# A change to a kernel

A Trainium2 kernel in Tile. Each change is traced through the code before it is run; then its result is given, and at the end why.

## The inputs

From the reference program:

~~~python
D_MODEL = 1024
BATCH = 1
SEQ = 4096
DEPTH = 1
CTX_LEN = 256
GRID_W = 64
D_HYENA = D_MODEL // 2
D_RNN = D_MODEL // 2
D_MIX = D_HYENA + D_RNN
RNN_HEADS = 8
RNN_BLOCK = D_RNN // RNN_HEADS
D_IN = 4 * D_HYENA + 2 * D_RNN
HYENA_SHORT = 3
RNN_CONV = 4
FILTER_EMB = 33
FILTER_BANDS = (FILTER_EMB - 1) // 2
FILTER_HIDDEN = 64
FILTER_TARGET = 1e-2
FAST_DECAY = 0.3
SLOW_DECAY = 1.5
RG_C = 8.0
EPS = 1e-6
kernel_name = "hyena_rglru_hybrid_dit_block"
~~~

The reference program's inputs, by name, type and shape:

~~~text
x: float32 [1, 4096, 1024]
c: float32 [1, 1024]
ctx: float32 [1, 256, 1024]
c_ctx: float32 [1024]
w_mod: float32 [1, 1024, 3072]
b_mod: float32 [1, 3072]
norm_g: float32 [1, 1024]
w_in: float32 [1, 1024, 3072]
hy_conv_w: float32 [1, 3, 1536]
hy_conv_b: float32 [1, 1536]
f_w1: float32 [1, 33, 64]
f_b1: float32 [1, 64]
f_w2: float32 [1, 64, 64]
f_b2: float32 [1, 64]
f_w3: float32 [1, 64, 64]
f_b3: float32 [1, 64]
f_w4: float32 [1, 64, 1024]
f_freq: float32 [1, 3, 64]
hy_bias: float32 [1, 512]
rg_conv_w: float32 [1, 4, 512]
rg_conv_b: float32 [1, 512]
rg_wa: float32 [1, 2, 8, 64, 64]
rg_ba: float32 [1, 2, 512]
rg_wx: float32 [1, 2, 8, 64, 64]
rg_bx: float32 [1, 2, 512]
rg_lam: float32 [1, 2, 512]
br_norm_h: float32 [1, 512]
br_norm_r: float32 [1, 512]
w_out: float32 [1, 1024, 1024]
final_g: float32 [1024]
~~~

## The kernel

This version passes the check below. Parts that the changes do not touch are left out, as marked.

~~~python
import itertools
import math
from contextlib import ExitStack
import numpy as np
import concourse.bass as bass
import concourse.tile as tile
from concourse import mybir
F32 = mybir.dt.float32
F16 = mybir.dt.float16
I32 = mybir.dt.int32
BF16 = mybir.dt.bfloat16
AF = mybir.ActivationFunctionType
OP = mybir.AluOpType
PSUM = bass.MemoryType.PSUM
DRAM = bass.MemoryType.DRAM
AX = mybir.AxisListType
T = 4096
TC = 256
D = 1024
NB = 4
WB = 12
FFT = 1.75
INV = 1.65
LAG = 3
DC = (1, 2, 4, 5, 5)
CT = 5
ML = 1
MK = 1
FS = 10
RQ = 1
OD = 7
OP1 = (0, 0)
RL = 8
IZ = 3
OP2 = 1
OP3 = 2
PW = ()
IA = (1, 1)
FL = (2, 3)
SIDE = 64
FG = 2
OX = (0, 0, 0, 0, 0, 0, 2, 0)
ET = mybir.EngineType
MS = ()
XS = ((1, 2), (1, 2))
PB = {"mm": 3, "fa": 2, "fb": 2, "sm": 1}
FD = 4.95
XK = ((6, 9), (1, 6))
NX = 11
D0 = (8, 11, 12, 13, 14, 16, 17, 17)
WO = (9, 13, 16)
SEQ = [(2, "zr"), (2, "x0"), (1, "x0"), (1, "zr"), (0, "x0"), (0, "zh"), (0, "zr"), (2, "zh"), (1, "zh")]
XL = [(6, "zr"), (5, "zr"), (4, "zr"), (3, "zr"), (2, "zr"), (1, "x0"), (0, "x0"), (2, "zh")]
DS = (1, 4, 7, 7, 9, 9, 10)
DA = ((11, 12, 14, 15, 15), (3, 4, 4, 6, 6), (0, 3, 5, 6, 8))
EPS = 1e-6
MAGIC = 1.5 * 2.0 ** 23
INV2PI = 1.0 / (2.0 * math.pi)
C1 = 6.28125
C2 = 2.0 * math.pi - 6.28125
PI_IN = 3.1415925
COLS = {"x0": 0, "x1": 4, "v": 8, "zh": 12, "xr": 16, "zr": 20}
def split16(a):
    hi = a.astype(np.float16)
    lo = (a - hi.astype(np.float64)).astype(np.float16)
    return hi, lo
def tables():
    f32 = np.float32
    t = {}
    quarter = D // 4
    omega = (1.0 / (f32(10000.0) ** (np.arange(quarter, dtype=f32) / f32(quarter)))).astype(f32)
    ang = (np.arange(64, dtype=f32)[:, None] * omega[None, :]).astype(f32)
    t["t_pos"] = np.concatenate([np.sin(ang), np.cos(ang)], axis=1).astype(f32)
    pos = np.arange(T, dtype=f32)
    tt = np.linspace(0.0, 1.0, T, dtype=f32)
    w = (f32(2.0 * math.pi) * pos / f32(T)).astype(f32)
    f = np.linspace(1e-4, 15, 16, dtype=f32)
    fw = (f[None, :] * w[:, None]).astype(f32)
    z = np.concatenate([tt[:, None], np.cos(fw), -np.sin(fw)], axis=1).astype(f32)
    n2 = np.arange(64)[:, None]
    j = np.arange(64)[None, :]
    pf = (64 * j + n2).reshape(-1)
    pb = (T - 64 * j - n2).reshape(-1)
    t["t_z"] = np.ascontiguousarray(np.concatenate([z[pf[:2048]], z[pf[2048:]]], axis=1).T)
    dec = np.zeros((128, 64), f32)
    dec[:64] = -tt[pf].reshape(64, 64).T
    db = np.where(pb == T, f32(-1e4), -tt[np.minimum(pb, T - 1)]).astype(f32)
    dec[64:] = db.reshape(64, 64).T
    t["t_dec"] = dec
    delta = np.abs(np.linspace(math.log(1e-2) / 1.5, math.log(1e-2) / 0.3, 512, dtype=f32))
# ... lines 91 to 142 left out
    return t
def bcast(ap, n=128):
    return bass.AP(tensor=ap.tensor, offset=ap.offset, ap=[[0, n]] + [list(p) for p in ap.ap])
class K:
    def __init__(self, tc, a, out, dbg=None):
        self.tc, self.nc, self.a, self.out, self.dbg = tc, tc.nc, a, out, dbg or {}
    def mm(self, out, lhsT, rhs, start, stop):
        self.nc.tensor.matmul(out, lhsT, rhs, start=start, stop=stop)
    def mms(self, out, lhsT, rhs, start, stop):
        with self.tc.high_priority(offset=-SIDE):
            self.mm(out, lhsT, rhs, start, stop)
    def pow2(self, pool, sumsq, m, q, tag, bufs=3):
        nc = self.nc
        h = pool.tile([128, 1], I32, name="p2h_" + tag, bufs=bufs)
        nc.vector.tensor_scalar(h, sumsq.bitcast(I32), 24, None, op0=OP.logical_shift_right)
        s = pool.tile([128, 1], I32, name="p2s_" + tag, bufs=bufs)
        nc.vector.tensor_scalar(s, h, -8388608.0, (m + 189) * 8388608.0, op0=OP.mult, op1=OP.add)
        r = pool.tile([128, 1], I32, name="p2r_" + tag, bufs=bufs)
        nc.vector.tensor_scalar(r, h, 8388608.0, (65 - m + q) * 8388608.0, op0=OP.mult, op1=OP.add)
        return s.bitcast(F32), r.bitcast(F32)
    def total(self, pool, psum, part, tag, bufs=2):
        pb = pool.tile([128, 1], BF16, name="p2b_" + tag, bufs=bufs)
        self.nc.vector.tensor_copy(pb, part)
        ps = psum.tile([128, 512], F32, name="sm", tag="sm", bufs=PB["sm"])
        self.mms(ps[:, :1], self.onesb, pb, True, True)
        t = pool.tile([128, 1], F32, name="p2t_" + tag, bufs=bufs)
        self.nc.vector.tensor_copy(t, ps[:, :1])
        return t
    def build(self):
        tc = self.tc
        with ExitStack() as es:
            self.dram = es.enter_context(tc.tile_pool(name="dram", bufs=1, space=DRAM))
            self.cp = es.enter_context(tc.tile_pool(name="cp", bufs=1))
            self.ps = es.enter_context(tc.tile_pool(name="ps", bufs=1, space=PSUM))
            dr = lambda n, s, d=F32: self.dram.tile(s, d, name=n)
            self.s1D = dr("s1D", [2, D])
            self.gD = dr("gD", [1, D])
            self.XD = [dr(f"XD{i}", [128, 2, 8, 512], F16) for i in range(6)]
            self.uD = [dr(f"uD{b}", [128, T]) for b in range(NB)]
            self.VuD = dr("VuD", [128, NB, 64, 256], F16)
# ... lines 183 to 191 left out
            self.wp = es.enter_context(tc.tile_pool(name="wp", bufs=1))
            self.xp_ = es.enter_context(tc.tile_pool(name="xq", bufs=1))
# ... lines 194 to 201 left out
    def pst(self, tag, bufs, shape=(128, 512)):
        return self.ps.tile(list(shape), F32, name=tag, tag=tag, bufs=PB[tag])
    def pull(self, gen, n=100000):
        for _ in range(n):
            if next(gen, "end") == "end":
                return
    def consts(self):
        nc, a, cp = self.nc, self.a, self.cp
        self.ident = cp.tile([128, 128], F32, name="ident")
        nc.scalar.dma_start(self.ident, a["t_id"])
        self.ones = cp.tile([128, 128], F32, name="ones")
        nc.vector.memset(self.ones, 1.0)
        self.onesb = cp.tile([128, 128], BF16, name="onesb")
        nc.vector.memset(self.onesb, 1.0)
        self.col = cp.tile([128, 110], F32, name="col")
        self.sT = cp.tile([128, 2, 8], F32, name="sT")
        self.usq = cp.tile([128, NB, 8], F32, name="usq")
        self.shl = cp.tile([128, 2, 8, 2], F16, name="shl")
        self.smax = cp.tile([128, 2], F32, name="smax")
        self.kp = cp.tile([128, 8], F32, name="kp")
        self.km = cp.tile([128, 8], F32, name="km")
        self.cs = cp.tile([128, NB], F32, name="cs")
        self.rrr = cp.tile([128, 32], F32, name="rrr")
        self.su = [None] * NB
    def ccol(self, i):
        return self.col[:, i:i + 1]
    def columns(self, pool):
        nc, a = self.nc, self.a
        rows = pool.tile([126, 128], F32, name="rows")
        nc.sync.dma_start(rows, a["rows"])
        ps = self.pst("sm", 1)
        nc.tensor.transpose(ps[:, :126], rows, self.ident[:126, :126])
        nc.scalar.activation(self.sT, ps[:, :16].rearrange("p (s k) -> p s k", s=2), AF.Silu)
        nc.vector.tensor_copy(self.col, ps[:, 16:126])
    def tap_sums(self):
        v, c = self.nc.vector, self.col
        self.sums = []
        for n, b, first in ((3, 12, 0), (4, NB, 48)):
            t = self.cp.tile([128, n + 1, b], F32, name=f"sums{n}")
# ... lines 241 to 245 left out
            if n == 4:
                v.tensor_add(t[:, n], t[:, n], tap(2))
            self.sums.append(t)
    def tap_scales(self, pool, name, j, es, be):
        nc = self.nc
        r = name == "xr"
        n, b, first = (4, NB, 48) if r else (3, 12, 0)
        k = j if r else COLS[name] + j
        bias = self.ccol((64 if r else 36) + k)
        sw = pool.tile([128, 4], F32, name="sw", bufs=WB + 4)
        nc.vector.tensor_scalar(sw[:, :n], self.col[:, first:first + b * n].rearrange("p (q b) -> p b q", b=b)[:, k, :],
                                es, None, op0=OP.mult)
        g = pool.tile([128, 5], F32, name="sg5", bufs=WB + 4)
        nc.vector.tensor_scalar(g[:, :n + 1], self.sums[int(r)].rearrange("p q b -> p b q")[:, k, :], be, bias,
                                op0=OP.mult, op1=OP.add)
        return sw, g
    def rsqrt(self, pool, ms, n, tag):
        v = self.nc.vector
        y = pool.tile([128, n], I32, name="rq_" + tag, bufs=2)
        v.tensor_scalar(y, ms.bitcast(I32), -0.5, 1597463007.0, op0=OP.mult, op1=OP.add)
        y = y.bitcast(F32)
        t = pool.tile([128, n], F32, name="rt_" + tag, bufs=2)
# ... lines 268 to 275 left out
    def mod(self, pool, ml, xp, part):
        nc, a, cp = self.nc, self.a, self.cp
        N = 256
        wm = []
        def load(ch):
            w = pool.tile([128, 8, N], F32, name="wm", bufs=4)
            for h in range(2):
                nc.sync.dma_start(w[:, 4 * h:4 * h + 4], a["w_mod"][4 * part + ch, :, 4 * h:4 * h + 4])
            wm.append(w)
        if part == 1:
            s1 = xp.tile([128, D], F32, name="s1", bufs=1)
            gr = pool.tile([2, D], F32, name="gr", bufs=1)
            nc.scalar.dma_start(gr, bcast(a["norm_g"][0], 2))
        else:
            sh32 = pool.tile([128, 8, 2], F32, name="sh32", bufs=1)
        bm = ml.tile([2, D], F32, name="bm", bufs=1)
# ... lines 292 to 295 left out
        for ch in range(5):
            if ch and part == 1:
                pb = self.pst("mm", 3)
                self.mm(pb[:, :N], self.ident[:2, 0:1].to_broadcast([2, 128]), mr, True, True)
                nc.vector.tensor_copy(s1[:, cs], pb[:, :N])
            elif ch:
                pt = self.pst("sm", 1)
# ... lines 303 to 312 left out
            mr = pool.tile([2, N], F32, name="mr", bufs=2)
            nc.vector.tensor_add(mr, ps[:2, :N], bm[:, cs])
            if part == 1:
                nc.vector.scalar_tensor_tensor(mr, mr, 1.0, gr[:, cs], op0=OP.add, op1=OP.mult)
                nc.scalar.dma_start(self.s1D[:, cs], mr)
        if part == 1:
            junk = pool.tile([128, D], F32, name="gr", bufs=1)
            self.s1, self.sx, self.rsx = s1, *self.xscale(junk, s1, 0)
            self.at(1, lambda: self.xmax(junk, 0))
            return
        q = cp.tile([128, 1], F32, name="shq")
        nc.scalar.activation(self.shl[:, 0], sh32, AF.Square, accum_out=q)
        t = self.total(cp, self.ps, q, "sh")
        s, self.rsh = self.pow2(cp, t, 15, 0, "sh", 1)
        nc.vector.tensor_scalar(self.shl[:, 0], sh32, s, None, op0=OP.mult)
        nc.vector.scalar_tensor_tensor(self.shl[:, 1], sh32, s, self.shl[:, 0], op0=OP.mult, op1=OP.subtract)
    def gate_gen(self):
        nc, a = self.nc, self.a
        for ch in range(8):
            c0 = 2048 + 128 * ch
            h = slice(128 * (ch % 2), 128 * (ch % 2) + 128)
            w = self.wp.tile([128, 8, 128], F32, name="wr", bufs=1)
            nc.sync.dma_start(w, a["w_mod"][8 + ch // 2, :, :, h])
            ps = self.pst("sm", 1)
            for k in range(8):
                self.mms(ps[:1, :128], self.sT[:, 0:1, k], w[:, k, :], k == 0, k == 7)
            bm = self.wp.tile([1, 128], F32, name="gb", bufs=1)
            nc.scalar.dma_start(bm, a["b_mod"][:, c0:c0 + 128])
            nc.vector.tensor_add(bm, ps[:1, :128], bm)
            nc.scalar.dma_start(self.gD[:, 128 * ch:128 * ch + 128], bm)
            yield
    def xscale(self, junk, s1, which):
        nc = self.nc
        q = self.cp.tile([128, 1], F32, name=f"s1q{which}")
        nc.scalar.activation(junk, s1, AF.Square, accum_out=q)
        sx, rsx = self.pow2(self.cp, q, 10, 0, f"sx{which}", 1)
        f = self.cp.tile([128, 2], F32, name=f"sxf{which}")
        for k, v in ((0, 1.0 / D), (1, EPS)):
            nc.vector.tensor_scalar(f[:, k:k + 1], rsx, rsx, v, op0=OP.mult, op1=OP.mult)
        return f, rsx
    def xmax(self, sq, which):
        self.nc.vector.tensor_reduce(self.smax[:, which:which + 1], sq, axis=AX.X, op=OP.max)
    def xload(self, pool, src, pos, xts=None, rp=None, lag=0):
        nc = self.nc
        xts = xts or [pool.tile([128, D], F32, name="xt", bufs=2) for k in range(2)]
        ss = pool.tile([128, 2], F32, name="ss", bufs=2)
        if pos is not None:
            q = nc.scalar if rp is not None or RQ else nc.sync
            rp = pool.tile([128, 2, 512], F32, name="rp", bufs=1) if rp is None else rp
            t = self.a["t_pos"]
            for h in range(2):
                q.dma_start(rp[64 * h:64 * h + 64], bass.AP(
                    tensor=t.tensor, offset=t.offset + 512 * (2 * pos + h), ap=[[0, 64], [1024, 2], [1, 512]]))
        for k in range(2):
            xt = xts[k]
            nc.sync.dma_start(xt, src[128 * k:128 * k + 128])
            if pos is not None:
                self.padd(xt[:, :512], xt[:, :512], rp[:, k])
                self.padd(xt[:, 512:], xt[:, 512:], self.cpos)
        def squares():
            with ExitStack() as es:
                if lag and IA[0]:
                    es.enter_context(self.tc.issue_after(self.eva))
                for k in range(2):
                    xh = pool.tile([128, D], F16, name="xh", bufs=2)
                    nc.scalar.activation(xh, xts[k], AF.Square, accum_out=ss[:, k:k + 1])
        if lag:
            self.at(lag, squares)
        else:
            squares()
        return xts, ss
    def xsplit(self, pool, xr, s1, sx, dsts, late=False):
        if late:
            with self.tc.issue_after(self.evd):
                self.xsplit(pool, xr, s1, sx, dsts)
            return
        nc = self.nc
        xts, ss = xr
        nc.vector.tensor_scalar(ss, ss, sx[:, 0:1], sx[:, 1:2], op0=OP.mult, op1=OP.add)
        rr = self.rsqrt(pool, ss, 2, "x")
        for k in range(2):
            xt = xts[k]
            nc.vector.scalar_tensor_tensor(xt, xt, rr[:, k:k + 1], s1, op0=OP.mult, op1=OP.mult)
            xh = pool.tile([128, D], F16, name="xh", bufs=2)
            nc.scalar.activation(xh, xt, AF.Copy)
            xl = pool.tile([128, D], F16, name="xlo", bufs=2)
            nc.gpsimd.tensor_sub(xl, xt, xh)
            nc.sync.dma_start_transpose(dsts[k][:, 0], xh)
            nc.sync.dma_start_transpose(dsts[k][:, 1], xl)
    def padd(self, out, x, y):
        self.nc.gpsimd.tensor_add(out, x, y)
    def pmul(self, out, x, y):
        self.nc.gpsimd.tensor_mul(out, x, y)
    def wprep(self, name, j, raw=None):
        nc, a, pool = self.nc, self.a, self.wp
        early = raw is not None
        if not early:
            raw = pool.tile([128, 8, 128], F32, name="wr", bufs=1)
            nc.sync.dma_start(raw, a["w_in"][COLS[name] + j])
        self.wn += 1
        wh = pool.tile([128, 2, 8, 128], F16, name="wh" if self.wn % 12 < 8 else "wz", bufs=8 if self.wn % 12 < 8 else 4)
        part = pool.tile([128, 1], F32, name="wq", bufs=WB)
        nc.scalar.activation(wh[:, 0], raw, AF.Square, accum_out=part)
        w = [wh, None, None, None, None, None]
        yield w
        t = self.total(pool, self.ps, part, "w", WB)
        s, rs = self.pow2(pool, t, 15, 0, "w", WB)
        nc.scalar.activation(wh[:, 0], raw, AF.Copy, scale=s)
        if name in PW and early:
            nc.scalar.activation(raw, raw, AF.Copy, scale=s)
            nc.gpsimd.tensor_sub(wh[:, 1], raw, wh[:, 0])
        else:
            nc.vector.scalar_tensor_tensor(wh[:, 1], raw, s, wh[:, 0], op0=OP.mult, op1=OP.subtract)
        es = pool.tile([128, 2], F32, name="es", bufs=WB)
# ... lines 427 to 435 left out
        be = pool.tile([128, 2], F32, name="be", bufs=WB)
        nc.vector.tensor_scalar(be, ps[:, :2], rs, self.rsh, op0=OP.mult, op1=OP.mult)
        w[2] = be
        if name in ("x0", "x1", "v", "xr"):
            w[5] = self.tap_scales(pool, name, j, es[:, 0:1], be[:, 0:1])
        yield w
    def inproj(self, w, xs):
        ps = self.pst("mm", 3)
        c = 0
        for x in xs:
            n = x.shape[-1]
            i = 0
            for k in range(8):
                for (wi, xi) in ((0, 0), (0, 1), (1, 0)):
                    self.mm(ps[:, c:c + n], w[0][:, wi, k, :], x[:, xi, k, :], i == 0, i == 23)
                    i += 1
            c += n
        return ps
    def conv(self, pool, tag, ps, w, h, i, last, halo, t, b, n=512):
# ... lines 455 to 471 left out
        halo = pool.tile([128, h], F32, name="ha" + tag, bufs=2)
        nc.scalar.activation(halo, t[:, b + n:b + n + h], AF.Identity, bias=g[:, h:h + 1])
        return halo
    def conv_down(self, pool, tag, ps, w, i, halo):
        nc = self.nc
        sw, g = w
        t = pool.tile([128, 514], F32, name="cva", bufs=2)
# ... lines 479 to 486 left out
        if i:
            halo = pool.tile([128, 2], F32, name="ha" + tag, bufs=2)
# ... lines 489 to 491 left out
        return t[:, 2 - z:e], 512 * i + 1 - z, e - 2 + z, halo
    def at(self, d, f):
        self.todo.setdefault(self.step + d, []).append(f)
    def tick(self):
        for f in self.todo.pop(self.step, []):
            f()
        self.step += 1
    def prep(self, W, nm, d=1, **k):
        g = self.wprep(*nm, **k)
        W[nm] = next(g)
        self.at(d, lambda: next(g))
        self.at(2 * d, lambda: next(g))
    def xtile(self):
        return self.xp_.tile([128, 2, 8, 512], F16, name="X", bufs=2)
    def pass_a(self):
        tc, nc, a = self.tc, self.nc, self.a
        with ExitStack() as es, ExitStack() as right:
            ap = es.enter_context(tc.tile_pool(name="ap", bufs=1))
            hy = es.enter_context(tc.tile_pool(name="hy", bufs=1))
            names = [("xr", j) for j in range(NB)] + [(n, j) for j in range(NB) for n in ("x1", "v")]
            W = {}
            self.wn = -1
            X = self.xtile()
            dst = lambda X, t: [X[:, :, :, 128 * (t + k):128 * (t + k) + 128] for k in range(2)]
            tok = lambda t0: a["x"][0, 128 * t0:128 * t0 + 256]
            ml_ = tc.tile_pool(name="ml", bufs=1, side="right")
            ml = ml_.__enter__()
            sp_ = tc.tile_pool(name="start", bufs=1)
            sp = sp_.__enter__()
            if True:
                self.columns(sp)
                self.tap_sums()
                m = self.mod(sp, ml, ap, 1)
                next(m)
                self.cpos = ap.tile([128, 512], F32, name="cpos")
                for h in range(2):
                    nc.scalar.dma_start(self.cpos[64 * h:64 * h + 64], a["t_pos"])
                xt = [hy.tile([128, 1028], F32, name="xc", bufs=4)[:, :D] for k in range(3)]
                xr = [self.xload(ap, tok(0), 0, xt[:2], xt[2].rearrange("p (k c) -> p k c", k=2)),
                      self.xload(ap, tok(2), 2)]
                raw = self.xp_.tile([128, NB, 8, 128], F32, name="X", bufs=2)
                for j in range(NB):
                    nc.sync.dma_start(raw[:, j], a["w_in"][COLS["xr"] + j])
                self.pull(m)
                m = self.mod(sp, ml, ap, 0)
                next(m)
                for k in range(2):
                    self.xsplit(ap, xr[k], self.s1, self.sx, dst(X, 2 * k))
                gs = [self.wprep("xr", j, raw[:, j]) for j in range(NB)]
                for k in range(2):
                    for j, g in enumerate(gs):
                        W["xr", j] = next(g)
                self.pull(m)
                for g in gs:
                    next(g)
            def wpair(k):
                raw = sp.tile([128, 2, 8, 128], F32, name="wm", bufs=4)
                for h in range(2):
                    nc.sync.dma_start(raw[:, h], a["w_in"][COLS[names[k + h][0]] + names[k + h][1]])
                gs = [self.wprep(*names[k + h], raw[:, h]) for h in range(2)]
                for _ in range(3):
                    for h in range(2):
                        W[names[k + h]] = next(gs[h])
            def recur():
                sp_.__exit__(None, None, None)
                self.rn = es.enter_context(tc.tile_pool(name="rn", bufs=1))
                self.rnn_consts(self.rn)
                self.carry = [[None] * NB, [None] * NB]
            def filt():
                self.pull(mlp)
                ml_.__exit__(None, None, None)
                self.flt = right.enter_context(tc.tile_pool(name="flt", bufs=1, side="right"))
                g = self.filter_setup(self.flt)
                next(g)
                for d in FL:
                    self.at(d, lambda: next(g))
            mlp = self.mlp(ml)
            for k in range(4):
                self.at(k, lambda k=k: wpair(NB + 2 * k))
            self.at(3, recur)
            self.at(3, lambda: nc.sync.dma_start(self.XD[0], X0))
            X0 = X
            ctx = self.ctx_in(ap, hy, W)
            for d in (0, 1, 2, 4):
                self.at(CT + d, lambda: next(ctx))
            for k in range(10):
                self.at(ML + k // MK, lambda: self.pull(mlp, 1))
            self.at(FS, filt)
            for n in range(16):
                self.at(FS + FG + int(FD * n), lambda n=n: self.filter_group(self.flt, n))
            halo = {nm: None for nm in names}
            nb = [(n, j) for n in ("x0", "zr", "zh") for j in range(NB)]
            self.WB, self.X = {}, {}
            for i in range(8):
                xcs = []
                for k, nm in enumerate(names[4:4 + OX[i]] + names[:4] + names[4 + OX[i]:]):
                    if i < 7 and k in XK[i > 0]:
                        h = XK[i > 0].index(k)
                        if h == 0:
                            Xn = self.xtile()
                        xr = self.xload(ap, tok(4 * (i + 1) + 2 * h), 4 * (i + 1) + 2 * h, lag=XS[i > 0][0])
                        self.at(XS[i > 0][1], lambda xr=xr, d=dst(Xn, 2 * h): self.xsplit(ap, xr, self.s1, self.sx, d, IA[1]))
                        if h and i < 5:
                            self.at(XS[i > 0][1] + 1, lambda i=i, X=Xn: nc.sync.dma_start(self.XD[i + 1], X))
                    j = nm[1]
                    ps = self.inproj(W[nm], [X])
                    p0 = 512 * i - 1 + (1 if i == 0 else 0)
                    if nm[0] == "xr":
                        if j % 2 == 0:
                            xcs.append(hy.tile([128, 1028], F32, name="xc", bufs=4))
                        t = xcs[-1]
                        n = 511 + (i > 0) + (i == 7)
                        c0 = n * (j % 2)
                        halo[nm] = self.conv(hy, f"xr{j}", ps, W[nm][5], 3, i, i == 7, halo[nm], t, c0 - (i == 0))
                        nc.sync.dma_start(self.xcD[j][:, p0:p0 + n], t[:, c0:c0 + n])
                        if j == 3:
                            for t, d in enumerate(DA[min(i, 2)]):
                                if t == 0:
                                    us = []
                                    self.at(d, lambda us=us, p0=p0, n=n, xcs=xcs: us.append(self.units_a(self.rn, p0, n, xcs)))
                                self.at(d, lambda us=us: next(us[0]))
                    else:
                        b = {"x1": 4, "v": 8}[nm[0]]
                        t = hy.tile([128, 514], F32, name="cv" + nm[0], bufs=2)
                        halo[nm] = self.conv(hy, f"{nm[0]}{j}", ps, W[nm][5], 2, i, i == 7, halo[nm], t, 0)
                        cnt = 512 - (i == 0) + (i == 7)
                        o = t[:, int(i == 0):int(i == 0) + cnt]
                        if b == 4:
                            o1 = o
                        else:
                            nc.vector.tensor_mul(o1, o1, o)
                            nc.sync.dma_start(self.uD[j][:, p0:p0 + cnt], o1)
                            nc.scalar.activation(o, o1, AF.Square, accum_out=self.usq[:, j, i:i + 1])
                    if i == 7:
                        self.prep(self.WB, nb[k])
                    self.tick()
                if i >= 6:
                    self.X[i] = X
                X = Xn
            while any(s < self.step + 8 for s in self.todo):
                self.tick()
    def ctx_in(self, ap, hy, W):
        nc, a, rn = self.nc, self.a, self.rn
        s1c = rn.tile([128, 1026], F32, name="xh", bufs=2)[:, :D]
        nc.sync.dma_start(s1c, bcast(self.s1D[1]))
        sq = rn.tile([128, 1026], F32, name="xh", bufs=2)[:, :D]
        sxc, rsxc = self.xscale(sq, s1c, 1)
        dst = [rn.tile([128, 2052], F16, name=n, bufs=2)[:, :2048].rearrange("p (x k c) -> p x k c", x=2, k=8)
               for n in ("R", "I")]
        self.xsplit(ap, self.xload(ap, a["ctx"][0], None), s1c, sxc, dst)
        yield
        self.xmax(sq, 1)
# ... lines 644 to 650 left out
        for j in range(NB):
            w = W["xr", j]
            nc.vector.tensor_scalar(w[1][:, 1:2], w[3], rsxc, None, op0=OP.mult)
            ps = self.inproj(w, dst)
            if j % 2 == 0:
                t = hy.tile([128, 1028], F32, name="xc", bufs=4)
                ctx.append(t)
            self.conv(hy, "ctx", ps, self.tap_scales(self.wp, "xr", j, w[1][:, 1:2], w[2][:, 1:2]), 3, 0, True, None,
                      t, TC * (j % 2) - 1, TC)
        us = zip(*[self.unit(rn, [(d, j) for d in range(2) for j in (2 * p, 2 * p + 1)], TC, ctx[p], lambda h: None)
                   for p in range(2)])
        for d in DC:
            self.at(d, lambda: next(us))
        yield
    def xc_scale(self, pool, W):
        nc = self.nc
        B = pool.tile([128, NB], F32, name="xb0")
        E = pool.tile([128, NB], F32, name="xb1")
        G = pool.tile([128, 16], F32, name="xb2")
        m = pool.tile([128, 1], F32, name="xb3")
        for j in range(NB):
            nc.vector.tensor_copy(B[:, j:j + 1], W["xr", j][4])
            be = W["xr", j][2]
            nc.vector.tensor_mul(G[:, 0:2], be, be)
            nc.vector.tensor_reduce(E[:, j:j + 1], G[:, 0:2], axis=AX.X, op=OP.add)
# ... lines 676 to 683 left out
        nc.vector.tensor_reduce(m, B, axis=AX.X, op=OP.add)
        self.sxr, self.rxr = self.pow2(self.cp, m, 15, 0, "xr", 1)
    def gprep(self, d, pool):
        nc, a = self.nc, self.a
        gw = self.wp.tile([128, NB, 2, 128], F32, name="wr", bufs=1)
        nc.sync.dma_start(gw, a["rg_w"][d])
        nc.vector.tensor_scalar(gw, gw, self.rxr, None, op0=OP.mult)
        gh = pool.tile([128, 2, NB, 2, 128], F16, name=f"gh{d}")
        gq = pool.tile([128, 1], F32, name=f"gq{d}")
# ... lines 693 to 699 left out
    def rnn_consts(self, pool):
        nc = self.nc
        lam = self.col[:, 84:92]
        t = lambda n: pool.tile([128, 8], F32, name=n)
# ... lines 704 to 719 left out
    def unit(self, pool, lanes, n, xc, fin, sig=None):
        nc = self.nc
        L = len(lanes)
        x2 = xc[:, :2 * n]
        xh = pool.tile([128, 2052], F16, name="xh", bufs=2)
# ... lines 725 to 728 left out
        R = pool.tile([128, 1026], F32, name="R", bufs=2)
        I = pool.tile([128, 1026], F32, name="I", bufs=2)
        for l, (d, j) in enumerate(lanes):
            for g, dst, bias in ((0, R, 68 + 4 * d + j), (1, I, 76 + 4 * d + j)):
                for q0 in range(0, n, 512):
                    m = min(512, n - q0)
                    c = n * (j % 2) + q0
                    ps = self.pst("fa" if g == 0 else "fb", 2)
                    for k, (gi, xi) in enumerate(((0, 0), (0, 1), (1, 0))):
                        self.mms(ps[:, :m], self.gh[d][:, gi, j, g, :], xh[:, 1026 * xi + c:1026 * xi + c + m], k == 0, k == 2)
                    nc.scalar.activation(dst[:, n * l + q0:n * l + q0 + m], ps[:, :m], AF.Sigmoid,
                                         bias=self.ccol(bias), scale=self.rg[d])
        if sig:
# ... lines 742 to 744 left out
        yield
        for l, (d, j) in enumerate(lanes):
            nc.scalar.activation(xc[:, n * l:n * l + n], R[:, n * l:n * l + n], AF.Tanh,
                                 scale=self.kp[:, 4 * d + j:4 * d + j + 1])
        for l, (d, j) in enumerate(lanes):
            nc.scalar.activation(R[:, n * l:n * l + n], R[:, n * l:n * l + n], AF.Exp,
                                 scale=self.km[:, 4 * d + j:4 * d + j + 1])
        Z = xc[:, :L * n]
        M = xh.bitcast(F32)[:, :L * n]
# ... lines 754 to 759 left out
        for l, (d, j) in enumerate(lanes):
            f = (lambda t: t) if d == 0 else (lambda t: t[:, ::-1])
            h, r = I[:, n * l:n * l + n], R[:, n * l:n * l + n]
            c = self.carry[d][j]
            nc.vector.tensor_tensor_scan(f(h), f(r), f(h), 0.0 if c is None else c, op0=OP.mult, op1=OP.add)
            self.carry[d][j] = self.cp.tile([128, 1], F32, name=f"car{d}{j}", bufs=2)
            nc.vector.tensor_copy(self.carry[d][j], h[:, n - 1:n] if d == 0 else h[:, 0:1])
        fin(I)
        yield
    def units_a(self, rn, p0, n, xcs):
        nc = self.nc
        def fin(js):
            def f(h):
                for l, j in enumerate(js):
                    nc.sync.dma_start(self.hfD[j][:, p0:p0 + n], h[:, n * l:n * l + n])
            return f
        return zip(*[self.unit(rn, [(0, 2 * p), (0, 2 * p + 1)], n, xcs[p], fin((2 * p, 2 * p + 1))) for p in range(2)])
    def mlp(self, pool):
        nc, a = self.nc, self.a
        ws = pool.tile([128, D], F32, name="bm", bufs=1)[:, :384].rearrange("p (l c) -> p l c", l=3)
        nc.scalar.dma_start(ws, a["f_w"])
        fc = pool.tile([128, 6], F32, name="fc")
        nc.vector.tensor_mul(fc[:, 0:3], self.col[:, 104:107], self.col[:, 107:110])
        nc.vector.tensor_copy(fc[:, 3:6], self.col[:, 107:110])
        for half in range(2):
            H = []
            for c in (2 * half, 2 * half + 1):
                z = pool.tile([66, 512], F32, name="x", bufs=4)
                nc.scalar.dma_start(z, a["t_z"][:, 512 * c:512 * c + 512])
                H.append(z)
            for l in range(3):
                for c in range(2):
                    ps = self.pst("fa" if c % 2 else "fb", 2)
                    self.mms(ps, ws[:66 if l == 0 else 128, l, :], H[c], True, True)
                    x = pool.tile([128, 512], F32, name="x", bufs=4)
                    q = pool.tile([128, 512], F32, name="q", bufs=3)
# ... lines 796 to 804 left out
            for c in (2 * half, 2 * half + 1):
                h = H[c % 2]
                hl = pool.tile([128, 2, 512], F16, name="q", bufs=3)
                nc.scalar.activation(hl[:, 0], h, AF.Copy)
                nc.vector.tensor_sub(hl[:, 1], h, hl[:, 0])
                hr = pool.tile([128, 2, 512], F16, name="q", bufs=3)
# ... lines 811 to 823 left out
    def filter_setup(self, pool):
        tc, nc, a = self.tc, self.nc, self.a
        self.st1 = pool.tile([128, 256], F16, name="st1")
        nc.scalar.dma_start(self.st1.rearrange("p (h m) -> p h m", h=2), a["t_s1"][2:4].rearrange("h p m -> p h m"))
        self.dl = pool.tile([128, 512], F32, name="dl")
        nc.scalar.dma_start(self.dl, bcast(a["t_delta"][0]))
        self.dcol = pool.tile([128, 64], F32, name="dcol")
        nc.scalar.dma_start(self.dcol, a["t_dec"])
        self.whl = pool.tile([128, 2, 512], F16, name="whl")
        self.acc = pool.tile([128, 512], F32, name="acc")
        nc.vector.memset(self.acc, 0.0)
        self.hb, self.sec = [], []
        for k in range(2):
            hb = pool.tile([128, 2, 4, 128], F16, name=f"hb{k}")
            nc.gpsimd.memset(hb, 0.0)
            self.hb.append(hb)
        tmp = pool.tile([128, 4, 512], F32, name="dec", bufs=1)
# ... lines 841 to 859 left out
    def filter_group(self, pool, g):
# ... lines 861 to 867 left out
        dec = pool.tile([128, 4, 512], F32, name="dec", bufs=1)
        for k, n in enumerate(grp):
            nc.scalar.activation(dec[:, k], self.dl, AF.Exp, scale=self.dcol[:, n:n + 1])
        for k, n in enumerate(grp):
            self.at(1 + k, lambda k=k, n=n: self.filter_row(pool, n, hb[:, :, n - n0, :], dec[:, k]))
    def filter_row(self, pool, n, hb, dec):
        nc = self.nc
        if len(self.sec) > 1:
            self.sec.pop(0)()
        ps = self.pst("fa", 2)
        for x, (hi, wi) in enumerate(((0, 0), (0, 1), (1, 0))):
            self.mms(ps, hb[:, hi, :], self.whl[:, wi, :], x == 0, x == 2)
        kd = pool.tile([128, 512], F32, name="kd", bufs=1)
        nc.vector.tensor_mul(kd, ps, dec)
        def norm():
            nc.scalar.activation(dec, kd, AF.Abs)
            self.padd(self.acc, self.acc, dec)
# ... lines 885 to 887 left out
        kh = pool.tile([128, 2, 512], F16, name="kh", bufs=2)
# ... lines 889 to 892 left out
        def second():
            ps = self.pst("fb", 2)
            for x, (ti, ki) in enumerate(((0, 0), (0, 1), (1, 0))):
                self.mms(ps, self.st1[:, 128 * ti:128 * ti + 128], kh[:, ki, :], x == 0, x == 2)
            vo = pool.tile([128, NB, 2, 128], F16, name="vk", bufs=2)
            pv = ps.rearrange("p (b c) -> p b c", c=128)
            nc.scalar.activation(vo[:, :, 0, :], pv, AF.Copy)
            nc.vector.tensor_sub(vo[:, :, 1, :], pv, vo[:, :, 0, :])
            nc.sync.dma_start(self.VkD[:, n, :], vo.rearrange("p b h c -> p (b h c)"))
        self.sec.append(second)
        if n == 0:
            for d in (1, 2):
                self.at(d, lambda: self.sec.pop(0)())
    def filter_l1(self, pool, kd):
        nc = self.nc
# ... lines 908 to 910 left out
        self.rl = self.cp.tile([128, NB], F32, name="rl")
# ... lines 912 to 915 left out
        br = pool.tile([1, 512], F32, name="kh", bufs=2)
# ... lines 917 to 919 left out
    def pass_b(self):
        with self.tc.tile_pool(name="rnb", bufs=1) as rn, self.tc.tile_pool(name="hyb", bufs=1) as hy:
            self.blocks_b(hy, rn)
    def blocks_b(self, hy, rn):
# ... lines 924 to 926 left out
        W = self.WB
# ... lines 928 to 930 left out
        st, X = {}, self.X
        done, rate = 0.0, FFT
        for q, (i, nm) in enumerate(seq):
            if (i, nm) in XL:
                k = need.pop(0)
                X[k] = self.xtile()
                nc.sync.dma_start(X[k], self.XD[k])
            if nm == "zr":
                if not st:
                    st[i] = self.units_b(rn, i)
                    next(st[i])
                nx = [s for s in seq[q + 1:] if s[1] == "zr"]
                if nx:
                    st[nx[0][0]] = g = self.units_b(rn, nx[0][0])
                    for d in (NX,) if nx[0][0] else D0:
                        self.at(d, lambda g=g: next(g))
                for d in DS if i else ():
                    self.at(d, lambda g=st[i]: next(g))
            for j in range(NB):
                w = W[nm, j]
                ps = self.inproj(w, [X[i]])
                if nm == "zr":
                    if j % 2 == 0:
                        z = rn.tile([128, 1024], F32, name="zr", bufs=2)
# ... lines 955 to 960 left out
                else:
                    z = hy.tile([128, 512], F32, name="zh", bufs=2)
# ... lines 963 to 971 left out
                if (i, nm, j) == (0, "x0", 3):
# ... lines 973 to 975 left out
                    for d, f in zip(WO, (lambda: self.wo_load(hy, 1), lambda: self.wo_pair(1), lambda: self.wo_load(hy, 0))):
                        self.at(d, f)
        while self.todo:
            self.tick()
        self.pull(fft)
    def inv_gen(self):
        yp = self.late.enter_context(self.tc.tile_pool(name="yp", bufs=1, side="right"))
        self.Y = [[yp.tile([128, T], F32, name=f"Y{b}")] for b in range(2)]
        self.Y.append([self.wp.tile([128, D], F32, name="wh", bufs=8) for k in range(4)])
        for b in range(3):
            yield from self.inv_block([self.zbuf(yp), self.zbuf(yp), lambda: self.wp.tile([128, 8, 256], F16, name="wr", bufs=1)], b, self.Y[b])
        self.yp = yp
    def units_b(self, rn, i):
        nc = self.nc
        xcs, hfs = [], []
        for p in range(2):
            xc = rn.tile([128, 1026], F32, name="xc", bufs=2)
            hf = rn.tile([128, 1024], F32, name="hf", bufs=2)
# ... lines 994 to 1000 left out
        def sig(p):
            def f():
                sg = rn.tile([128, 1024], F32, name="sg", bufs=1)
                nc.scalar.activation(sg, self.zr[p], AF.Sigmoid)
                self.pmul(self.zr[p], self.zr[p], sg)
            return f
# ... lines 1007 to 1017 left out
        qs = rn.tile([128, 2], F32, name="qs", bufs=2)
        sqs = rn.tile([128, 512], F32, name="sqs", bufs=1)
        for p in range(2):
# ... lines 1021 to 1027 left out
            sg = rn.tile([128, 1024], F32, name="sg", bufs=1)
# ... lines 1029 to 1033 left out
        for p in range(2):
            ht = rn.tile([128, 2, 1024], F16, name="ht", bufs=1)
# ... lines 1036 to 1039 left out
    def yscale(self, pool, i, qs, sqs, tag):
        nc = self.nc
        q = pool.tile([128, 1], F32, name="q1" + tag, bufs=2)
        nc.vector.tensor_reduce(q, qs, axis=AX.X, op=OP.add)
        t = self.total(pool, self.ps, q, "y" + tag)
        s, r = self.pow2(pool, t, 15, 0, "y" + tag, 2)
        ps = self.pst("sm", 1)
        for t in range(4):
            self.mms(ps[:, t:t + 1], sqs[:, 128 * t:128 * t + 128], self.ones[:, 0:1], True, True)
        ms = pool.tile([128, 4], F32, name="ms" + tag, bufs=2)
        nc.vector.tensor_scalar(ms, ps[:, :4], 1.0 / 512, EPS, op0=OP.mult, op1=OP.add)
        return self.rsqrt(pool, ms, 4, "y" + tag), (s, r)
    def fft_gen(self):
        tc, nc, a = self.tc, self.nc, self.a
        self.dn = self.cp.tile([128, 2, 64], F16, name="dn")
        nc.scalar.dma_start(self.dn, a["t_dn"])
        with tc.tile_pool(name="s1u", bufs=1, side="right") as pool:
            st1 = pool.tile([128, 256], F16, name="st1u")
            nc.scalar.dma_start(st1.rearrange("p (h m) -> p h m", h=2), a["t_s1"][0:2].rearrange("h p m -> p h m"))
            yield from self.s1u_gen(pool, st1)
        for b in range(NB):
            nc.vector.tensor_scalar(self.cs[:, b:b + 1], self.rl[:, b:b + 1], self.su[b], 128.0, op0=OP.mult, op1=OP.mult)
        with tc.tile_pool(name="slot", bufs=1, side="right") as pool:
            yield from self.slot_gen(pool)
    def s1u_gen(self, pool, st1):
        nc = self.nc
        for j in range(NB):
            u = pool.tile([128, T], F32, name="u", bufs=1)
            for h in range(2):
                nc.sync.dma_start(u[:, 2048 * h:2048 * h + 2048], self.uD[j][:, 2048 * h:2048 * h + 2048])
            tot = self.cp.tile([128, 1], F32, name=f"ut{j}")
# ... lines 1071 to 1073 left out
            for q in range(4):
                ua = pool.tile([128, 16, 2, 64], F16, name="ua", bufs=1)
# ... lines 1076 to 1078 left out
                ut = pool.tile([128, 16, 128], F16, name="ut", bufs=2)
                nc.sync.dma_start_transpose(ut, ua.rearrange("c n h m -> c (n h m)"))
                for g in range(4):
                    vo = pool.tile([128, 4, 2, 128], F16, name="vo", bufs=2)
# ... lines 1083 to 1092 left out
    def slot_gen(self, pool):
        nc, a = self.nc, self.a
        st = {}
        def load(s):
            vu = pool.tile([128, NB, 256], F16, name="vu", bufs=3)
            vk = pool.tile([128, 1024], F16, name="vki", bufs=3)
            tb = pool.tile([128, 4, 128], F16, name="tb", bufs=LAG + 3)
            for h in range(2):
                p = slice(64 * h, 64 * h + 64)
                nc.sync.dma_start(vu[p], self.VuD[64 * h + s].rearrange("b n e -> n b e"))
                nc.sync.dma_start(vk[p], self.VkD[64 * h + s])
            nc.sync.dma_start(tb, a["t_s2"][s])
            st[s] = (vu, vk, tb)
        def fwd(s):
# ... lines 1107 to 1116 left out
            kf = pool.tile([128, NB, 2, 64], F32, name="kf", bufs=2)
            nc.scalar.activation(kf.rearrange("p b r k -> p (b r k)"), pk, AF.Copy, scale=2.0 ** -16)
            u4 = pu.rearrange("p (b r k) -> p b r k", b=NB, r=2)
            A = pool.tile([128, NB, 2, 64], F32, name="A", bufs=2)
            B = pool.tile([128, NB, 2, 64], F32, name="B", bufs=1)
# ... lines 1122 to 1128 left out
        def post(s):
            A, tb = st[s]
            yy = pool.tile([128, NB, 2, 128], F16, name="yy", bufs=2)
            yv = A.rearrange("p b r k -> p b (r k)")
            nc.scalar.activation(yy[:, :, 0, :], yv, AF.Copy, scale=0.125)
            nc.vector.scalar_tensor_tensor(yy[:, :, 1, :], yv, 0.125, yy[:, :, 0, :], op0=OP.mult, op1=OP.subtract)
            yt = pool.tile([128, 8, 128], F16, name="yt", bufs=3)
            nc.sync.dma_start_transpose(yt, yy.rearrange("p b h k -> p (b h k)"))
            st[s] = (yt, tb)
        def inv(s):
            yt, tb = st.pop(s)
            yv = yt.rearrange("k (b h) c -> k h b c", h=2)
            ps = self.pst("fb", 2)
            for x, (ti, yi) in enumerate(((2, 0), (2, 1), (3, 0))):
                self.mms(ps, tb[:, ti, :], yv[:, yi], x == 0, x == 2)
            zo = pool.tile([128, NB, 2, 128], F16, name="zo", bufs=2)
            pv = ps.rearrange("p (b c) -> p b c", c=128)
            nc.scalar.activation(zo[:, :, 0, :], pv, AF.Copy)
            nc.vector.tensor_sub(zo[:, :, 1, :], pv, zo[:, :, 0, :])
            nc.sync.dma_start(self.ZD[:, s, :], zo.rearrange("p b h c -> p (b h c)"))
# ... lines 1149 to 1160 left out
    def zbuf(self, pool):
        return lambda: pool.tile([128, 8, 256], F16, name="oz", bufs=2)
    def pieces(self, y, t0, n):
        w = T // len(y)
        for t in range(t0, t0 + n, min(w, n)):
            yield t, y[t // w][:, t % w:t % w + min(w, n)]
# ... lines 1167 to 1189 left out
    def phase_out(self):
        tc, nc, a = self.tc, self.nc, self.a
        od = self.late.enter_context(tc.tile_pool(name="od", bufs=1))
        self.cpos = od.tile([128, 512], F32, name="cpos")
# ... lines 1194 to 1196 left out
        self.xts = [od.tile([128, D], F32, name=f"oxt{k}") for k in range(5)] + self.wraw
        order = [4 * c + t for c in range(7, -1, -1) for t in range(4)]
        xt, hrs = [], {}
        self.rd = 0
        def load(n):
            while len(xt) < min(n, 32):
                xt.append(self.oresid(od, order[len(xt)]))
        def rhalf(n):
            while self.rd < min(n, 32):
                tt = order[self.rd]
                c = tt // 4
                if c not in hrs:
                    hrs[c] = self.hload(od, c)
                load(self.rd + 1)
                self.ohalf(xt[self.rd], hrs[c], tt % 4, self.wo[1], self.rrr[:, tt:tt + 1])
                self.rd += 1
        rhalf(1)
        o2 = self.o2 = self.late.enter_context(tc.tile_pool(name="o2", bufs=1))
        self.fg = o2.tile([128, D], F32, name="fg")
        nc.scalar.dma_start(self.fg, bcast(a["final_g"]))
        self.Y.append([self.xp_.tile([128, T], F32, name="X", bufs=2)])
        inv = self.inv_block([self.zbuf(self.yp), self.zbuf(self.yp), lambda: self.wp.tile([128, 8, 256], F16, name="wr", bufs=1)][:IZ], 3, self.Y[3])
# ... lines 1219 to 1229 left out
        for n in range(32):
# ... lines 1231 to 1234 left out
            if k < 7 and t == OP1[k > 0]:
                prep = self.oprep(od, 6 - k)
                next(prep)
            self.ohalf(xt[n], hh, t, self.wo[0], rh[:, t:t + 1])
            self.ofinal(od, order[n], xt[n], 2 if n == 31 else 1)
            load(n + 10)
            rhalf(n + RL)
# ... lines 1242 to 1247 left out
    def wo_load(self, hy, r):
        nc, a = self.nc, self.a
        if r:
            self.glb = [hy.tile([128, 514], F32, name="cva", bufs=2) for h in range(2)]
# ... lines 1252 to 1254 left out
            self.wraw = [self.wp.tile([128, D], F32, name="wh", bufs=8) for b in range(NB)]
        junk = hy.tile([128, 512], F32, name="zh", bufs=2).bitcast(F16)
        q = self.cp.tile([128, NB], F32, name=f"woq{r}")
        for b, w in enumerate(self.wraw):
            r0 = 512 * r + 128 * b
            nc.sync.dma_start(w, a["w_out"][0, r0:r0 + 128, :])
# ... lines 1261 to 1265 left out
    def wo_scale(self, r):
        t = self.cp.tile([128, 1], F32, name=f"wot{r}")
        self.nc.vector.tensor_reduce(t, self.woq, axis=AX.X, op=OP.add)
        t = self.total(self.cp, self.ps, t, "wo")
        self.wos[r], self.rwo[r] = self.pow2(self.cp, t, 15, 0, f"wo{r}", 1)
    def wo_pair(self, r):
        nc = self.nc
        self.wo_scale(r)
        wo = []
        if r:
            wr = self.xtile().rearrange("p x k c -> p (x k c)").rearrange("p (b x c) -> p b x c", b=NB, x=2)
        for b in range(NB):
            w = wr[:, b] if r else self.wp.tile([128, 2, D], F16, name="wz", bufs=4)
            nc.scalar.activation(w[:, 0], self.wraw[b], AF.Copy, scale=self.wos[r])
            nc.vector.scalar_tensor_tensor(w[:, 1], self.wraw[b], self.wos[r], w[:, 0], op0=OP.mult, op1=OP.subtract)
            wo.append(w)
        self.wo[r] = wo
    def hload(self, od, c):
        hr = od.tile([128, 2, NB, 512], F16, name="hl", bufs=3)
        self.nc.scalar.dma_start(hr, self.hlD[:, c])
        return hr
    def oresid(self, od, tt):
        nc, a = self.nc, self.a
        xt = self.xts.pop(0)
        self.xts.append(xt)
        nc.scalar.dma_start(xt, a["x"][0, 128 * tt:128 * tt + 128])
        rp = od.tile([128, 512], F32, name="orp", bufs=1)
        for h in range(2):
            nc.scalar.dma_start(rp[64 * h:64 * h + 64], bcast(a["t_pos"][2 * tt + h], 64))
        self.padd(xt[:, :512], xt[:, :512], rp)
        self.padd(xt[:, 512:], xt[:, 512:], self.cpos)
        return xt
    def oprep(self, od, c):
        nc = self.nc
        t0 = 512 * c
        pool = od if c % 2 else self.yp
        zs = [pool.tile([128, 2, 512], F32, name="oz", bufs=2) for p in range(2)]
# ... lines 1303 to 1307 left out
        acc = self.o2.tile([128, 512], F32, name="oacc", bufs=1)
        for b in range(NB):
# ... lines 1310 to 1312 left out
            sq = acc if b == 0 else self.o2.tile([128, 512], F32, name="osq", bufs=2)
# ... lines 1314 to 1318 left out
        hl = od.tile([128, 2, NB, 512], F16, name="hl", bufs=3)
        qs = od.tile([128, 2], F32, name="oqs", bufs=2)
# ... lines 1321 to 1329 left out
        yield hl, rr
    def ohalf(self, xt, hl, t, w, rr):
        nc = self.nc
        for half in range(2):
            hs = slice(512 * half, 512 * half + 512)
            ps = self.pst("mm", 3)
            i = 0
            for b in range(NB):
                for (yi, wi) in ((0, 0), (0, 1), (1, 0)):
                    self.mm(ps, hl[:, yi, b, 128 * t:128 * t + 128], w[b][:, wi, hs], i == 0, i == 11)
                    i += 1
            nc.vector.scalar_tensor_tensor(xt[:, hs], ps, rr, xt[:, hs], op0=OP.mult, op1=OP.add)
    def ofinal(self, od, tt, xt, parts=1):
        nc = self.nc
        jk = od.tile([128, D], F16, name="ojk", bufs=1)
        s2 = od.tile([128, 2], F32, name="os2", bufs=2)
        hs = [slice(D // parts * k, D // parts * (k + 1)) for k in range(parts)]
        for k, h in enumerate(hs):
            nc.scalar.activation(jk[:, h], xt[:, h], AF.Square, accum_out=s2[:, k:k + 1])
        if parts == 2:
            nc.vector.tensor_add(s2[:, 0:1], s2[:, 0:1], s2[:, 1:2])
# ... lines 1351 to 1353 left out
        for h in hs:
            nc.vector.scalar_tensor_tensor(xt[:, h], xt[:, h], r2, self.fg[:, h], op0=OP.mult, op1=OP.mult)
            nc.sync.dma_start(self.out[0, 128 * tt:128 * tt + 128, h], xt[:, h])
_INS = ['x', 'c', 'ctx', 'c_ctx', 'w_mod', 'b_mod', 'norm_g', 'w_in', 'hy_conv_w', 'hy_conv_b', 'f_w1', 'f_b1',
        'f_w2', 'f_b2', 'f_w3', 'f_b3', 'f_w4', 'f_freq', 'hy_bias', 'rg_conv_w', 'rg_conv_b', 'rg_wa', 'rg_ba',
        'rg_wx', 'rg_bx', 'rg_lam', 'br_norm_h', 'br_norm_r', 'w_out', 'final_g']
def layout(g):
# ... lines 1361 to 1368 left out
    mlp = np.zeros((128, 3, 128), g['f_w1'].dtype)
    for l, n in enumerate(('f_w1', 'f_w2', 'f_w3')):
        k = g[n].shape[1]
        for h in range(2):
            mlp[k * h:k * h + k, l, 64 * h:64 * h + 64] = g[n][0]
    o['f_w'] = mlp
    gates = np.zeros((2, 128, 4, 2, 128), g['rg_wa'].dtype)
    for k, n in enumerate(('rg_wa', 'rg_wx')):
        for d in range(2):
            for h in range(8):
# ... lines 1379 to 1382 left out
def build(tc, aps, out):
    K(tc, aps, out).build()
def kernel(**inputs):
# ... lines 1386 to 1392 left out
    for n, arr in given.items():
        arrays[f"in_{n}"] = arr
        aps[n] = nc.dram_tensor(f"in_{n}", arr.shape, mybir.dt.from_np(arr.dtype), kind="ExternalInput").ap()
    out = nc.dram_tensor("out", (1, T, D), F32, kind="ExternalOutput").ap()
# ... lines 1397 to 1401 left out
~~~

## The check

Each version is built for the chip and then run in the instruction-level simulator with its race detector on. The run must end, and the outputs must be finite and agree with the reference within bounds. A version can fail by a data race, a semaphore race, a deadlock, NaN or inf, wrong values, a read of memory that it has not written, or a refusal by the build. The simulator fills memory that was never written with NaN and refuses most reads of bytes that still belong to an earlier tile. Tile gives a tile its slot at its first write; tiles of one tag take their slots in the order in which the code first writes them, while other ready work may be reordered; a deadlock over slots is found when the kernel is built.

## Change 1, to the kernel above

~~~diff
--- before.py
+++ after.py
@@ -42,10 +42,10 @@
 OX = (0, 0, 0, 0, 0, 0, 2, 0)
 ET = mybir.EngineType
 MS = ()
-XS = ((1, 2), (1, 2))
+XS = ((1, 2, 3), (1, 3, 4))
 PB = {"mm": 3, "fa": 2, "fb": 2, "sm": 1}
 FD = 4.95
-XK = ((6, 9), (1, 6))
+XK = ((5, 8), (0, 5))
 NX = 11
 D0 = (8, 11, 12, 13, 14, 16, 17, 17)
 WO = (9, 13, 16)
@@ -352,7 +352,7 @@
         return f, rsx
     def xmax(self, sq, which):
         self.nc.vector.tensor_reduce(self.smax[:, which:which + 1], sq, axis=AX.X, op=OP.max)
-    def xload(self, pool, src, pos, xts=None, rp=None, lag=0):
+    def xload(self, pool, src, pos, xts=None, rp=None, lag=None):
         nc = self.nc
         xts = xts or [pool.tile([128, D], F32, name="xt", bufs=2) for k in range(2)]
         ss = pool.tile([128, 2], F32, name="ss", bufs=2)
@@ -366,7 +366,8 @@
         for k in range(2):
             xt = xts[k]
             nc.sync.dma_start(xt, src[128 * k:128 * k + 128])
-            if pos is not None:
+        def sums():
+            for k, xt in enumerate(xts):
                 self.padd(xt[:, :512], xt[:, :512], rp[:, k])
                 self.padd(xt[:, 512:], xt[:, 512:], self.cpos)
         def squares():
@@ -377,8 +378,11 @@
                     xh = pool.tile([128, D], F16, name="xh", bufs=2)
                     nc.scalar.activation(xh, xts[k], AF.Square, accum_out=ss[:, k:k + 1])
         if lag:
-            self.at(lag, squares)
+            self.at(lag[0], sums)
+            self.at(lag[1], squares)
         else:
+            if pos is not None:
+                sums()
             squares()
         return xts, ss
     def xsplit(self, pool, xr, s1, sx, dsts, late=False):
@@ -589,10 +593,10 @@
                         h = XK[i > 0].index(k)
                         if h == 0:
                             Xn = self.xtile()
-                        xr = self.xload(ap, tok(4 * (i + 1) + 2 * h), 4 * (i + 1) + 2 * h, lag=XS[i > 0][0])
-                        self.at(XS[i > 0][1], lambda xr=xr, d=dst(Xn, 2 * h): self.xsplit(ap, xr, self.s1, self.sx, d, IA[1]))
+                        xr = self.xload(ap, tok(4 * (i + 1) + 2 * h), 4 * (i + 1) + 2 * h, lag=XS[i > 0])
+                        self.at(XS[i > 0][2], lambda xr=xr, d=dst(Xn, 2 * h): self.xsplit(ap, xr, self.s1, self.sx, d, IA[1]))
                         if h and i < 5:
-                            self.at(XS[i > 0][1] + 1, lambda i=i, X=Xn: nc.sync.dma_start(self.XD[i + 1], X))
+                            self.at(XS[i > 0][2] + 1, lambda i=i, X=Xn: nc.sync.dma_start(self.XD[i + 1], X))
                     j = nm[1]
                     ps = self.inproj(W[nm], [X])
                     p0 = 512 * i - 1 + (1 if i == 0 else 0)
~~~

### Trace

1. The hunks, in order.
- Constants: `XS` becomes three lags, `(1, 2, 3)` for i = 0 and `(1, 3, 4)` afterwards. `XK` moves the load slots from `(6, 9), (1, 6)` to `(5, 8), (0, 5)`.
- `xload` signature: the default of `lag` goes from 0 to None.
- `xload` body: the position adds move into a closure `sums()`, which touches `xt` (two slots), `rp` (one slot) and `self.cpos` on GpSimd.
- `xload` tail: with a lag, `sums` runs at `lag[0]` and `squares` at `lag[1]`. Otherwise both run at once, `sums` only if `pos` is given.
- `pass_a`: the split moves to `XS[..][2]` and the `XD` store one step after it. No PSUM tag or shape changes.

2. Closure values. `sums` iterates over `xts` and reads `rp` from the enclosing call, and `rp` is not rebound after the call returns. `self.cpos` is set in `pass_a` before the first `xload` and is rebound only in `phase_out`. The context load passes `pos=None` and no lag, so `if pos is not None` skips `sums`. The two startup loads run `sums` at once, with `rp` given or allocated. All operands are SBUF float32 tiles, legal for GpSimd. Nothing fails here.

3. Step arithmetic. The loop runs 12 names per i and ends each iteration with `self.tick()`. An action registered in iteration s with `self.at(d, ...)` is stored under s + d and is emitted after the body of iteration s + d. Counting from the value of `self.step` at loop entry:
- i = 0: load A in body 5, `sums` tick 6, `squares` tick 7, `xsplit` tick 8. Load B in body 8, `sums` tick 9, `squares` tick 10, `xsplit` tick 11, `XD[1]` tick 12.
- i = 1: load in body 12, ticks 13, 15, 16; load in body 17, ticks 18, 20, 21, store at tick 22.
- i = 6, the last with loads: bodies 72 and 77, splits at ticks 76 and 81, before body 84 reads the new X.

4. Is X complete before `inproj` reads it? The second split for i = 1 is emitted at tick 11, before body 12. Later ones are at k = 9 of their block. The third `X` tile is first written at tick 8, as before the change (6 + 2). The order of emission gives the dependency, so this closes.

5. Does `rp`, with one slot, get overwritten early? A's reads are at tick 6 and B's write is in body 8. In block 1 the reads are at tick 13 and the next write in body 17. Each old reader is emitted before the new tile's write, which waits for the release.

6. Does load B conflict with A's late split over `xt`? Body 8 writes B's two `xt` tiles, while A's `xsplit` is emitted at tick 8, after that body. With `bufs=2` B's DMAs wait for A's release. A's split takes `xh` and `xlo` tiles ahead of B's `squares` at tick 10. It needs nothing of B's, and other ready work may go ahead of a DMA that lacks its slot. Alone, this is a stall and no cycle.

7. Who else takes `xt` from `ap` in this window? `ctx_in` does: `self.xsplit(ap, self.xload(ap, a["ctx"][0], None), s1c, sxc, dst)`. It is registered by `for d in (0, 1, 2, 4): self.at(CT + d, lambda: next(ctx))` with `CT = 5`. Its first part therefore runs at tick 5. The printed registrations are followed by the loop with no tick between, so tick 5 is the one that ends iteration 5. The lines of `ctx_in` up to its first `yield` are printed.

8. The old order for comparison. Load A was in body 6. The context's load, squares and split were all emitted at tick 5, so its `xt` tiles had every accessor ahead of A's writes.

9. The new order around `xt`. `XK[0]` holds 5, so body 5 emits load A, which writes `xt` tiles A0 and A1. They fill both slots. Tick 5 then emits the context load, whose tiles C0 and C1 need those slots. A slot is released only after all accessors of its tile, and those of A0 and A1 include `sums` at tick 6, `squares` at tick 7 and `xsplit` at tick 8. C0 and C1 cannot be written until A's `squares` and `xsplit` have run.

10. Can A's `squares` run ahead of the context? That needs an `xh` tile: `xh = pool.tile([128, D], F16, name="xh", bufs=2)` with `pool` = `ap`. The context load has no lag, so it calls `squares()` at tick 5, in the same pool and tag. The first writes of tag `xh` in code order are:
- context squares, two tiles, tick 5;
- context split, two tiles, tick 5;
- A's squares, two tiles, tick 7;
- A's split, two tiles, tick 8.

Tiles of one tag are first written in code order, so A's squares must follow the context's four. The context's first square reads `xts[0]` = C0.

11. The chain closes into a cycle. C0's DMA waits for the release of A0. A0's release waits for A's `squares` and `xsplit`. A's `squares` waits for its turn in `xh` behind the context's squares. Those wait for the data in C0. Free `xh` slots do not help, because the order of first writes holds A back. Reordering of other ready work does not help either, since every member waits on another member.

12. Do unseen lines matter? The omitted part of `ctx_in` comes after its first yield, so it cannot separate these accesses. The omitted part of `rsqrt` adds at most further users. The cycle rests on `xload`, `xsplit`, the loop and `ctx_in` as printed.

13. Remaining places. `ss` has two slots, and the context's `ss` comes between A's and B's. Its first write sits behind the same cycle and adds no separate fault. In later blocks the loads are five and seven steps apart with splits four steps after, so `xt` is free each time.

14. Forecast. The late split of A against B in step 6 is only a stall. The `xt`/`xh` cycle of steps 9 to 11 does not depend on timing and is met while slots are assigned, before any data is computed. The build is expected to find a deadlock over slots.

Verdict before the run: it deadlocks (chance of passing: 4 in 100).

### Result

The version deadlocked.

~~~text
DeadlockException: Deadlock detected!
Tile gb_10291 (needed by I-10292, InstDMACopy from kernel.py::340) is waiting for a slot of tag 'gb' (without tag= or offset=, a tile's tag is its name) of pool 'wp' (bufs=1); all of that tag's slots are held by gb_10236.
Tile xt_1391 (needed by I-1394, InstDMACopy from kernel.py::368) is waiting for a slot of tag 'xt' (without tag= or offset=, a tile's tag is its name) of pool 'ap' (bufs=2); all of that tag's slots are held by xt_1331, xt_1332.
Tile rp_2240 (needed by I-2241, InstDMACopy from kernel.py::364) is waiting for a slot of tag 'rp' (without tag= or offset=, a tile's tag is its name) of pool 'ap' (bufs=1); all of that tag's slots are held by rp_1634.
Tile wr_7134 (needed by I-7135, InstDMACopy from kernel.py::415) is waiting for a slot of tag 'wr' (without tag= or offset=, a tile's tag is its name) of pool 'wp' (bufs=1); all of that tag's slots are held by wr_7077.
Tile wh_7079 (needed by I-7081, InstActivation from kernel.py::419) is waiting for a slot of tag 'wh' (without tag= or offset=, a tile's tag is its name) of pool 'wp' (bufs=8); all of that tag's slots are held by wh_346, wh_349, wh_352, wh_355, wh_660, wh_663, wh_798, wh_801.
Tile dec_2586 (needed by I-2587, InstActivation from kernel.py::874) is waiting for a slot of tag 'dec' (without tag= or offset=, a tile's tag is its name) of pool 'flt' (bufs=1); all of that tag's slots are held by dec_2282.
If the tiles on a line above must be live at the same time, raise bufs= for their tag or give some of them another tag.
  line 1401, in kernel: with tile.TileContext(nc) as tc:
~~~

## Trying a fix

Steps 9 to 11 found it: `xt_1391` in pool `ap` is the context's tile, and `xt_1331` and `xt_1332` are load A's. Only the first slot 5 of `XK` is at fault; load A has to follow the context's load, squares and split at tick 5.

~~~diff
--- before.py
+++ after.py
@@ -46,5 +46,5 @@
 PB = {"mm": 3, "fa": 2, "fb": 2, "sm": 1}
 FD = 4.95
-XK = ((5, 8), (0, 5))
+XK = ((6, 8), (0, 5))
 NX = 11
 D0 = (8, 11, 12, 13, 14, 16, 17, 17)
~~~

Load A moves to body 6, after all context accesses to `xt` and `xh`; its sums, squares and split become ticks 7, 8 and 9. Load B stays in body 8, after the old `rp` is read, and splits at tick 11, before body 12. The remaining risk is B's `xt` write waiting for A's split, now emitted one body later. That split needs nothing of B's, so only a stall is expected. No buffer grows. Chance of passing: 86 in 100.

The patched version passed the check.

The patched version passed in the simulator and was not run on a chip. The run confirms that slot 6 cures the fault, with no order added. It also shows that the second load at slot 8, ahead of the first one's split at tick 9, closes no cycle. Given up: the earlier first slot, and the second load's `xt` transfers still wait for that split. The lags were not tested one by one.

## Why change 1 failed

The deciding rule is Tile's: a slot is taken at first write, in code order within a tag, and is released after all accessors of the tile. The context's tiles stood behind the first load in `xt` and ahead of its squares in `xh`; `ss`, first written through `accum_out`, has the same order as `xh`. Before the change, slot 6 of `XK` put that load after the tick that runs the context's load, squares and split.

On a chip. The build stops while the instructions are being ordered, so no program exists and nothing reaches a chip.

The trace in hindsight. The forecast was right, and steps 9 to 11 decided it. The message shows the `xt` half; the `xh` half follows from the printed order and is not named there.

Step 13 is false in "the context's `ss` comes between A's and B's". That is the order of the tile() calls. By first write the context's `ss` (squares, tick 5) precedes A's (squares, tick 7), so `ss` gives the cycle a second arm.

Step 12's "at most further users" for `rsqrt` guesses at left-out lines, though the cycle does not need them. Step 6's "a stall and no cycle" is borne out as to the cycle: the patched version keeps that overlap, with the split one tick later, and passed. Whether the load stalled was not measured.

To carry over. When a load is moved earlier and its consumers are deferred, list every other user of its tags and of its consumers' tags by first write. A user emitted between the load and those consumers can wait for the load's slot while standing ahead of its consumers in another tag.
